# A change to a kernel

A Trainium2 kernel in raw Bass. Each change is traced through the code before it is run; then its result is given, and at the end why.

## The inputs

From the reference program:

~~~python
D_MODEL = 1024
BATCH = 1
SEQ = 512
DEPTH = 2
N_MIXERS = 2
EPS = 1e-6
SSM_EXPAND = 2
SSM_D_INNER = SSM_EXPAND * D_MODEL
SSM_HEAD_DIM = 64
SSM_HEADS = SSM_D_INNER // SSM_HEAD_DIM
SSM_GROUPS = 8
SSM_HEADS_PER_GROUP = SSM_HEADS // SSM_GROUPS
SSM_STATE = 128
SSM_CONV = 4
SSM_CHUNK = 128
SSM_BC_DIM = SSM_GROUPS * SSM_STATE
SSM_CONV_DIM = SSM_D_INNER + 2 * SSM_BC_DIM
SSM_IN_DIM = SSM_D_INNER + SSM_CONV_DIM + SSM_HEADS
ATT_HEAD_DIM = 64
ATT_Q_HEADS = D_MODEL // ATT_HEAD_DIM
ATT_KV_HEADS = 4
ATT_GQA = ATT_Q_HEADS // ATT_KV_HEADS
ATT_WIDTH = ATT_Q_HEADS * ATT_HEAD_DIM
ATT_KV_WIDTH = ATT_KV_HEADS * ATT_HEAD_DIM
ATT_IN_DIM = 2 * ATT_WIDTH + 2 * ATT_KV_WIDTH
WINDOW = 128
ATT_BLOCK = 128
ROPE_THETA = 500000.0
ROPE_DIM = ATT_HEAD_DIM // 4
N_SSM_LAYERS = (DEPTH + 1) // 2
N_ATT_LAYERS = DEPTH // 2
CHUNK = 64
D_CONV = D_MODEL // 2
N_CONV_GROUPS = 4
CONV_WIDTH = 31
D_POOL = D_MODEL // 2
POOL_WINDOWS = (2, 4, 8, 16)
HG_HEADS = 8
HG_DV = HG_DK
def setup_inputs(seed=0):
    out = dict(first_inputs(seed))
    for name, value in second_inputs(seed + 1).items():
        if name != "x":
            out[name + "_2"] = value
    return out
def setup_inputs(seed=0):
    import zlib
    import numpy as np
    out = dict(_drawn_inputs(seed))
    spreads = {}
    factors = {'att_sinks': 6.453,
     'cp_dw_b_2': 8.0,
     'cp_ln_g_2': 3.464,
     'cp_ln_b_2': 8.0,
     'cp_pool_scale_2': 2.769,
     'hg_gn_g_2': 3.843}
    for name, (base, spread) in spreads.items():
        noise = np.random.default_rng([zlib.crc32(name.encode()), seed]).standard_normal(out[name].shape)
        drawn = base * np.exp(spread * noise) if base else spread * noise
        out[name] = __import__('jax').numpy.asarray(drawn.astype(out[name].dtype))
    for name, factor in factors.items():
        out[name] = (out[name] * factor).astype(out[name].dtype)
    return out
~~~

## The kernel

This version passes the check below. Parts that the changes do not touch are left out, as marked.

~~~python
from contextlib import ExitStack
import concourse.bass as bass
import numpy as np
from concourse import mybir
ALU = mybir.AluOpType
ACT = mybir.ActivationFunctionType
AX = mybir.AxisListType
F32 = mybir.dt.float32
F32R = mybir.dt.float32r
I32 = mybir.dt.int32
U32 = mybir.dt.uint32
P = 128
L = 512
D = 1024
KT = D // P
NCH = L // P
EPS = 1e-6
SI = 2048
# ... lines 19 to 21 left out
HD = 64
SB0, SC0, SDT0 = 2 * SI, 2 * SI + 1024, 2 * SI + 2048
TAPS = 4
KVH = 4
CW = 31
# ... lines 27 to 32 left out
HP = P // 2
DFF = 2816
FT = DFF // P
UC = 256
LEAD = {"ssm": 2, "att": 2, "cp": 2, "up0": 1, "hg": 1, "up1": 1}
HALVES = 4
# ... lines 39 to 47 left out
P_CONVW, P_DW = 0, 128
P_PRE, P_POST, P_CONVB, P_GATE, P_MIX, P_FFN, P_FINAL, P_GN = 256, 272, 288, 320, 336, 352, 368, 376
P_DWB, P_LNG, P_LNB, P_PSC, P_LB, P_SKIP = 384, 388, 392, 396, 400, 416
# ... lines 51 to 84 left out
        self.tiles, self.first, self.last = tiles, first, last
        self.cols = max(c + n for c, _, n in pieces)
def plan(w):
    units, phases = [], {}
    state = {"tile": 0}
    def add(name, weight, columns, shares):
        u0, t0 = len(units), state["tile"]
# ... lines 92 to 96 left out
        lo, hi, a, b = phases.get(name, (u0, None, t0, None))
        phases[name] = (lo, len(units), a, state["tile"])
# ... lines 99 to 133 left out
def build(nc, x, positions, pre_norm, post_norm, ssm_w_in, ssm_conv_w, ssm_conv_b, ssm_dt_bias,
# ... lines 135 to 138 left out
    units, phases = plan({
        "ssm_in": ssm_w_in[0], "ssm_out": ssm_w_out[0], "att_in": att_w_in[0], "att_out": att_w_out[0],
        "cp_in": cp_w_in[0], "cp_out": cp_w_out[0], "hg_in": hg_w_in[0], "hg_out": hg_w_out[0],
        "w1": [ffn_w1[0], ffn_w1[1]], "w3": [ffn_w3[0], ffn_w3[1]], "w2": [ffn_w2[0], ffn_w2[1]]})
# ... lines 143 to 148 left out
    def tiles_of(name):
        return range(phases[name][2], phases[name][3])
# ... lines 151 to 153 left out
        first = range(u0, u0 + LEAD.get(name, 0))
# ... lines 155 to 161 left out
    def end_of(name):
        return unit_end[phases[name][1] - 1]
    split0, n = {}, 0
    for name, count in (("pre0", KT), ("y", 16), ("pre1", KT), ("att", KT), ("pre2", KT), ("cp", KT),
# ... lines 166 to 173 stand in the diff
        def sem(name):
            return ctx.enter_context(nc.semaphore(name))
        cst = sb("cst", [P, C_N])
        ones = sb("ones", [P, P])
        prm = sb("prm", [P, 4 * P])
        eps_col = sb("eps_col", [P, 1])
        xT = sb("xT", [P, KT, L])
        hh_at = nc.sbuf_base() if callable(nc.sbuf_base) else nc.sbuf_base
        hh = sb("hh", [P, KT, L], F32R)
        hl = sb("hl", [P, KT, L], F32R)
# ... lines 184 to 186 left out
        sq = sb("sq", [P, 2, L])
        val = sb("val", [P, 2, L])
        root = sb("root", [P, L])
        rstd = sb("rstd", [P, L])
        sqsum = sb("sqsum", [P, L])
# ... lines 192 to 197 left out
            def take(self, name, shape, dt=F32):
                size = 4
                for d in shape[1:]:
                    size *= d
                t = nc.alloc_sbuf_tensor_at(name, shape, dt, offset=a0 + self.at)
                self.at += -(-size // 32) * 32
                assert self.at <= arena_bytes, (name, self.at)
                return t
        ident = cst[:, C_ID:C_ID + P]
        R = Region()
# ... lines 208 to 210 left out
        R = Region()
# ... lines 212 to 227 left out
        R = Region(after_y - 12 * 2048)
        dtmp = [R.take(f"m_dt{i}", [SH, L]) for i in range(10)]
        acs = R.take("m_acs", [SH, L])
        hcol = R.take("m_hcol", [SH, 4])
# ... lines 232 to 238 stand in the diff
        yo_a = nc.alloc_sbuf_tensor_at("a_yo", [P, KT, L], F32, offset=a0 + R.at)
# ... lines 240 to 244 left out
        kd = R.take("a_kd", [P, 2, 2, L])
# ... lines 246 to 253 left out
        R = Region(2048)
        trig = [R.take(f"a_trig{i}", [P, L]) for i in range(3)]
        R = Region()
# ... lines 257 to 264 left out
        ub = R.take("c_u", [P, 4, 16 + L])
# ... lines 266 to 271 left out
        R = Region()
        gh = R.take("f_h", [P, FT, L], F32R)
        gl = R.take("f_l", [P, FT, L], F32R)
        rows_out = nc.alloc_sbuf_tensor_at("rows_out", [P, NCH, D], F32, offset=hh_at)
        R = Region()
        hoh = R.take("h_oh", [P, KT, L], F32R)
# ... lines 278 to 282 left out
        hg = R.take("h_g", [P, 3, L])
        XL = R.take("h_x", [P, 3, L])
        SM = R.take("h_sm", [P, 2, L])
# ... lines 286 to 292 left out
        gp = [ctx.enter_context(nc.psum_tensor(f"gp{i}", [P, L], F32)) for i in range(4)]
        mp = [ctx.enter_context(nc.psum_tensor(f"mp{i}", [P, L], F32)) for i in range(4)]
# ... lines 295 to 299 left out
        gemm_part = sem("gemm_part")
        bank_read = [sem(f"bank_read{i}") for i in range(4)]
        value_ready, hi_ready, split_done = sem("value_ready"), sem("hi_ready"), sem("split_done")
        sq_ready, sq_added, sum_ready, rstd_ready = (sem(s) for s in ("sq_ready", "sq_added", "sum_ready", "rstd_ready"))
# ... lines 304 to 317 left out
        bc_ready, e_ready, seg_ready, dec_ready, gc_ready = (sem(s) for s in (
# ... lines 319 to 325 stand in the diff
        s_ready, s_read, m_ready, p_ready, pn_ready, pt_turned, pt_copied, pv_done = (sem(s) for s in (
# ... lines 327 to 347 left out
        def tile_whole(eng, t):
            eng.wait_ge(gemm_part, part_end[t])
        def tile_taken(eng, t):
            eng.wait_ge(bank_read[t % 4], t // 4 + 1)
        def out_tile(name, k):
            return phases[name][2] + k
        in_names = ["ssm", "att", "cp", "up0", "hg", "up1"]
        out_names = ["ssm_out", "att_out", "cp_out", "down0", "hg_out", "down1"]
# ... lines 356 to 362 left out
        norm_cols = (P_PRE, P_PRE + KT, P_MIX, P_FFN, P_MIX + KT, P_FFN + KT, P_FINAL)
# ... lines 364 to 396 left out
        def _(sp):
# ... lines 398 to 402 left out
            for q, (u, i) in enumerate(halves):
# ... lines 404 to 415 left out
                dst = stage[:, s, 0:(kb - ka) * un.cols].rearrange("p (k n) -> p k n", k=kb - ka)
                for c, n0, w in un.pieces:
                    src = un.w[(un.k0 + ka) * P:(un.k0 + kb) * P, n0:n0 + w].rearrange("(k p) n -> p k n", p=P)
                    sp.dma_start(dst[:, :, c:c + w], src).then_inc(landed[s], 16)
            for c in range(NCH):
                sp.wait_ge(odd_ready if c % 2 else even_ready, c // 2 + 1)
# ... lines 422 to 431 stand in the diff
            return dp[:, g, :] if g < 2 else sig[:, g - 2, :]
        @block.gpsimd
        def _(pool):
            count = [0] * HALVES
            for q, (u, i) in enumerate(halves):
                un, s = units[u], q % HALVES
# ... lines 438 to 448 left out
                if q < EARLY:
                    pool.wait_ge(hi_done, q + 1)
                    pool.tensor_tensor(wl[:, s, part], stage[:, s, part], wh[:, s, part].bitcast(F32),
                                       ALU.subtract).then_inc(early_split, 1)
                    continue
                pool.tensor_scalar(wl[:, s, part], stage[:, s, part], -1.0, 1.0, ALU.mult,
# ... lines 455 to 466 stand in the diff
                q = place[u, half]
# ... lines 468 to 472 left out
            def weights_at(u, k):
                un, half = units[u], int(k >= units[u].kt // 2)
# ... lines 475 to 486 stand in the diff
                            weights_whole(u, k // (KT // 2))
                        for m, t in enumerate(units[u].tiles):
                            if k == 0 and t >= 4:
                                pe.wait_ge(bank_read[t % 4], t // 4)
                            cols = slice(m * P, (m + 1) * P)
                            bank = gp[t % 4]
                            pe.matmul(bank[:, :], wvh[:, cols], hi(k), start=(k == 0), stop=False)
                            pe.matmul(bank[:, :], wvl[:, cols], hi(k), start=False, stop=False)
                            mm = pe.matmul(bank[:, :], wvh[:, cols], lo(k), start=False, stop=(k == KT - 1))
                            if k == KT // 2 - 1 and t == units[u].tiles[-1]:
# ... lines 497 to 503 stand in the diff
                for u in range(u0 + lead, u1):
                    un = units[u]
                    for m, t in enumerate(un.tiles):
                        bank = gp[t % 4]
                        if m == 0:
                            weights_whole(u, 0)
                        if un.first and t >= 4:
                            pe.wait_ge(bank_read[t % 4], t // 4)
                        for k in range(un.kt):
                            if k == un.kt // 2:
                                yield
                                if m == 0:
                                    weights_whole(u, 1)
                            kk = un.k0 + k
                            if t == t0:
                                pe.wait_ge(split_done, split(kk) + 1)
                            cols = slice(m * P, (m + 1) * P)
                            start = un.first and k == 0
                            stop = un.last and k == un.kt - 1
                            wvh, wvl = weights_at(u, k)
                            pe.matmul(bank[:, :], wvh[:, cols], hi(kk), start=start, stop=False)
                            pe.matmul(bank[:, :], wvl[:, cols], hi(kk), start=False, stop=False)
                            mm = pe.matmul(bank[:, :], wvh[:, cols], lo(kk), start=False, stop=stop)
                            if k == un.kt // 2 - 1 and m == len(un.tiles) - 1:
# ... lines 528 to 536 stand in the diff
                        pass
                else:
# ... lines 539 to 546 stand in the diff
                if k % 2 == 0:
# ... lines 548 to 564 left out
            def mamba():
# ... lines 566 to 616 left out
                def y_tile(g, t):
# ... lines 618 to 621 left out
                    for c in range(NCH):
                        s = slice(c * P, (c + 1) * P)
                        for j in range(2):
                            h = 2 * t + j
                            mm = pe.matmul(mp[t][j * HD:(j + 1) * HD, s], xdt[:, c, h * HD:(h + 1) * HD], G[:, h, s],
                                           start=True, stop=(c == 0))
                        for j in range(2 if c else 0):
                            h = 2 * t + j
                            mm = pe.matmul(mp[t][j * HD:(j + 1) * HD, s], Hs[:, c - 1, h * HD:(h + 1) * HD],
                                           EC[:, h, s], start=False, stop=True)
                    mm.then_inc(y_ready, 1)
                gran_out = granules("ssm_out", lambda k: (hh if k < KT else hl)[:, k % KT, :],
                                    lambda k: yl[:, k, :], lambda k: split0["y"] + k)
                for g in range(SG + 1):
                    def mix(slot):
                        if g == 0:
                            if slot == 5:
# ... lines 639 to 654 left out
                    for slot in range(6):
                        if g < SG and (g or slot > 1):
                            run(gran, 2)
                        mix(slot)
                        if g == SG:
                            run(gran_out, (2, 4, 4, 4, 4, 4)[slot])
# ... lines 661 to 670 stand in the diff
                        if j < 2 and h:
# ... lines 672 to 674 left out
                        src = qraw[:, j, :] if j < 2 else kvraw[:, :]
# ... lines 676 to 706 left out
                def pv(h, i):
# ... lines 708 to 714 stand in the diff
                                           vt[:, h % 2, n - 1 + half, :], pT[:, i % 2, j, half, :],
                                           start=(half == 0 or n == 0), stop=(half == 1))
                    mm.then_inc(pv_done, 1)
                gran_out = granules("att_out", lambda k: oh[:, k, :], lambda k: ol[:, k, :],
                                    lambda k: split0["att"] + k)
                for h in range(KVH + 1):
                    for k in range(11):
                        if h < KVH:
                            run(gran, (2, 1, 1, 1, 1, 1, 1, 1, 0, 1, 0)[k])
# ... lines 724 to 735 left out
                        rotate(h, (2,))
# ... lines 737 to 743 stand in the diff
                    if t >= 2:
                        pe.wait_ge(conv_ready, t - 1)
                    for m in range(8):
                        for b in range(SHIFTS):
                            mm = pe.matmul(mp[t % 2][b * CB:(b + 1) * CB, :], taps[:, m, t, b, :],
                                           shifted[t % 3][:, b, m * SHIFTS:m * SHIFTS + L],
                                           start=(m == 0), stop=(m == 7))
                    mm.then_inc(conv_whole, 1)
                run(gran, 16)
                convolve(0)
                run(gran, 4)
                convolve(1)
                run(gran)
                convolve(2)
                pe.wait_ge(poolw_landed, 16)
# ... lines 759 to 765 stand in the diff
                pe.wait_ge(conv_ready, 3)
                for t in range(4):
                    if t == 3:
                        pe.wait_ge(conv_ready, 4)
                    mm = pe.matmul(mp[0][:, :], ones[:, :], acc[:, t, :], start=(t == 0), stop=(t == 3))
                mm.then_inc(mean_ready, 1)
                gran = granules("cp_out", lambda k: ch[:, k, :], lambda k: cl[:, k, :],
                                lambda k: split0["cp"] + (k + 4) % KT)
                run(gran, 3)
                for t in range(4):
                    pe.wait_ge(lsq_ready, t + 1)
                    pe.matmul(mp[1][:, :], ones[:, :], sq[:, t % 2, :], start=(t == 0),
                              stop=(t == 3)).then_inc(var_ready, 1)
                run(gran)
# ... lines 780 to 789 left out
            def hgrn():
# ... lines 791 to 800 left out
                        tile_taken(pe, tiles_of("hg")[0] + 8 * (n // 2) + j)
# ... lines 802 to 838 left out
                    tile_taken(pe, tiles_of("hg")[0] + 8 * p + 4 + j)
# ... lines 840 to 883 left out
# ... lines 884 to 890 stand in the diff
                    mm = pe.transpose(mp[k % 2][:, c * P:(c + 1) * P], val[:, k % 2, c * P:(c + 1) * P], ident)
# ... lines 892 to 894 left out
            conv_pool()
# ... lines 896 to 902 stand in the diff
        @block.scalar
        def _(act):
            steps = [0]
            def step(ins):
                ins.then_inc(act_step, 1)
                steps[0] += 1
# ... lines 909 to 920 stand in the diff
                else:
# ... lines 922 to 950 stand in the diff
                for k in range(KT):
# ... lines 952 to 962 stand in the diff
# ... lines 963 to 966 left out
            def mamba():
# ... lines 968 to 971 left out
                act.activation(u[:, :], u[:, :], ACT.Identity, bias=hcol[:, 0:1]).then_inc(dt_read, 1)
# ... lines 973 to 1014 left out
                def decay_between(g, h):
                    act.wait_ge(seg_ready, 4 * g + h + 1)
                    act.activation(G[:, h, :], G[:, h, :], ACT.Exp, scale=-1.0).then_inc(dec_ready, 1)
                def gate_square(g, t):
                    n = 2 * g + t
                    act.wait_ge(yg_ready, n + 1)
                    act.activation(sq[:, t, :], val[:, t, :], ACT.Square).then_inc(gsq_ready, 1)
# ... lines 1022 to 1028 stand in the diff
                    p = g - 1
                    for slot in range(6):
# ... lines 1031 to 1053 left out
                        if g < SG:
# ... lines 1055 to 1058 left out
                            if slot == 4:
# ... lines 1060 to 1069 stand in the diff
                def gate(h, j):
                    tile_taken(act, tiles_of("att")[0] + 5 * h + 3 + j)
# ... lines 1072 to 1082 left out
                def copy_p(h, i):
# ... lines 1084 to 1087 left out
                    act.activation(pT[:, i % 2, :, k0:, :],
                                   mp[2][:, :].rearrange("p (j k i) -> p j k i", j=2, k=2)[:, :, k0:, :],
                                   ACT.Copy).then_inc(pt_copied, 1)
# ... lines 1091 to 1093 left out
                for h in range(KVH + 1):
                    for k in range(12):
                        if h:
                            if 0 <= k - 2 < 8:
# ... lines 1098 to 1109 stand in the diff
                def shift(t):
# ... lines 1111 to 1117 left out
                def add_bias(t):
                    act.wait_ge(conv_whole, t + 1)
                    act.activation(acc[:, t, :], mp[t % 2][:, :], ACT.Identity,
                                   bias=prm[:, P_DWB + t:P_DWB + t + 1]).then_inc(conv_ready, 1)
# ... lines 1122 to 1129 left out
                add_bias(0)
# ... lines 1131 to 1137 stand in the diff
                                   scale=prm[:, P_PSC + g:P_PSC + g + 1]).then_inc(value_ready, 1)
                    act.wait_ge(value_ready, n0 + g + 1)
                    act.activation(ch[:, 4 + g, :], ub[:, g, 16:], ACT.Copy).then_inc(hi_ready, 1)
                add_bias(3)
                for t in range(4):
# ... lines 1143 to 1145 left out
                    act.activation(sq[:, t % 2, :], acc[:, t, :], ACT.Square).then_inc(lsq_ready, 1)
                load_ln()
                act.wait_ge(var_ready, 4)
                inverse_root(mp[1], 4 * P, lrstd[:, :]).then_inc(lrstd_ready, 1)
                for t in range(4):
                    act.wait_ge(ln_ready, t + 1)
                    act.activation(acc[:, t, :], acc[:, t, :], ACT.Silu,
                                   bias=prm[:, P_LNB + t:P_LNB + t + 1]).then_inc(value_ready, 1)
# ... lines 1154 to 1166 stand in the diff
                act.activation(lbc[:, 0:2, :], lbc[:, 0:2, :], ACT.Exp).then_inc(lb_exp, 1)
                t0 = tiles_of("hg")[0]
                def take(p, j):
                    if j in (2, 3):
                        v, f, done = hb[:, p % 2, j - 2, :], ACT.Sigmoid, fsig_ready
                    elif j >= 6:
                        v, f, done = hg[:, (2 * p + j - 6) % 3, :], ACT.Silu, hgate_ready
                    else:
                        return
                    tile_taken(act, t0 + 8 * p + j)
                    act.activation(v, v, f).then_inc(done, 1)
# ... lines 1178 to 1202 left out
                def copy_vt(p, j):
# ... lines 1204 to 1206 left out
                    act.activation(hvt[:, p % 2, j, :], mp[2][:, :], ACT.Copy).then_inc(vt_ready, 1)
                def head_square(n):
# ... lines 1209 to 1211 left out
                    act.activation(sq[:, n % 2, :], mp[3][:, :], ACT.Square).then_inc(hsq_ready, 1)
                def head_root(n):
                    act.wait_ge(hsum_ready, n + 1)
                    if n:
# ... lines 1216 to 1222 stand in the diff
                        if p:
# ... lines 1224 to 1247 left out
            def last_norm():
# ... lines 1249 to 1255 stand in the diff
                load_ln()
                act.wait_ge(sum_ready, r + 1)
                step(act.activation(root[:, 0:NCH], mp[3][:, 0:NCH], ACT.Ln, bias=eps_col[:, 0:1], scale=1.0 / D))
                after()
                act.activation(rstd[:, 0:NCH], root[:, 0:NCH], ACT.Exp, scale=-0.5).then_inc(rstd_ready, 1)
                act.wait_ge(rstd_ready, r + 1)
                for c in (1, 3):
                    act.activation(rows_out[:, c, :], rows_out[:, c, :], ACT.Copy,
                                   scale=rstd[:, c:c + 1]).then_inc(odd_ready, 1)
# ... lines 1265 to 1277 left out
        def _(dve):
            steps = [0]
            def step(ins):
                ins.then_inc(dve_step, 1)
                steps[0] += 1
                return steps[0]
            def after(n=None):
                dve.wait_ge(dve_step, steps[0] if n is None else n)
            def value_slot(n):
                if n >= 2:
                    dve.wait_ge(split_done, n - 1)
                return val[:, n % 2, :]
            def low(n, hi, lo):
                dve.wait_ge(hi_ready, n + 1)
                dve.tensor_tensor(lo, val[:, n % 2, :], hi.bitcast(F32), ALU.subtract).then_inc(split_done, 1)
            def value_of_x(v, k):
                x_wait(dve, v, k)
                col = norm_cols[v] + k
                dve.tensor_scalar(value_slot(split0[f"pre{v}"] + k), xT[:, k, :], prm[:, col:col + 1], None,
                                  ALU.mult).then_inc(value_ready, 1)
# ... lines 1298 to 1312 stand in the diff
                    if k < KT:
# ... lines 1314 to 1321 stand in the diff
                dve.wait_ge(x_turned, k + 1)
                dve.tensor_copy(xT[:, k, :], mp[1 + k % 2][:, :]).then_inc(x_tile, 1)
# ... lines 1324 to 1326 left out
            dve.tensor_copy(prm[:, 2 * P:3 * P], mp[0][:, 2 * P:3 * P]).then_inc(prm_ready, 1)
# ... lines 1328 to 1335 left out
            def mamba():
# ... lines 1337 to 1341 left out
                def take(g, j):
                    t, n = ssm0 + 6 * g + j, 4 * g + j
                    tile_whole(dve, t)
                    if j >= 4:
                        if g:
                            dve.wait_ge(yg_ready, 2 * g - 5 + j)
                        dst = sz[:, j - 4, :]
                    else:
                        if n >= 2:
                            dve.wait_ge(conv_done, n - 1)
                        dst = raw[:, n % 2, TAPS - 1:]
                    dve.tensor_tensor(dst, gp[t % 4][:, :], rstd[:, :], ALU.mult).then_inc(bank_read[t % 4], 1)
# ... lines 1354 to 1472 left out
                for g in range(SG + 1):
                    p = g - 1
                    for slot in range(6):
# ... lines 1476 to 1506 left out
                        if g == SG:
                            for k in y_split[slot]:
# ... lines 1509 to 1529 stand in the diff
                    after()
                    step(dve.tensor_scalar(posf[:, :], posf[:, :], cst[:, C_INV:C_INV + 1], None, ALU.mult))
                    after()
                    for dst, shift in ((sinT, 0.0), (cosT, 0.25)):
                        step(dve.tensor_scalar(t0[:, :], posf[:, :], 0.15915494309189535, shift, ALU.mult, ALU.add))
# ... lines 1535 to 1585 left out
                def take(h, j):
                    t = tiles_of("att")[0] + 5 * h + j
                    tile_whole(dve, t)
                    if h:
                        dve.wait_ge(qk_ready, h)
                    dst = qraw[:, j, :] if j < 2 else kvraw[:, :] if j == 2 else sgate[:, h % 2, j - 3, :]
                    dve.tensor_tensor(dst, gp[t % 4][:, :], rstd[:, :], ALU.mult).then_inc(bank_read[t % 4], 1)
                def rope(h, tiles):
                    t0 = tiles_of("att")[0] + 5 * h
# ... lines 1595 to 1617 left out
                for h in range(KVH + 1):
                    for k in range(12):
# ... lines 1620 to 1637 left out
                        if h < KVH and k == 10:
                            if h == 0:
                                dve.wait_ge(sin_done, 1)
# ... lines 1641 to 1651 stand in the diff
                x_wait(dve, 6, k)
                if k >= 2:
                    dve.wait_ge(out_turned, k - 1)
                else:
                    dve.wait_ge(split_done, n - 1)
                dve.tensor_scalar(val[:, k % 2, :], xT[:, k, :], prm[:, P_FINAL + k:P_FINAL + k + 1], None,
                                  ALU.mult).then_inc(value_ready, 1)
            def add_to_x(name, v):
                for k in range(KT + 1):
                    if k < KT:
                        t = out_tile(name, k)
                        tile_whole(dve, t)
                        dve.tensor_tensor(xT[:, k, :], gp[t % 4][:, :], xT[:, k, :], ALU.add).then_inc(bank_read[t % 4], 1)
                        if v == 6:
                            out_value(k)
                        else:
                            value_of_x(v, k)
                    if k > 0:
                        if v == 6:
# ... lines 1671 to 1678 stand in the diff
                for b in (2, 3):
# ... lines 1680 to 1685 stand in the diff
                                           eye[:, :].unsqueeze(1).unsqueeze(1).to_broadcast([P, 8, SHIFTS, CB]),
# ... lines 1687 to 1693 stand in the diff
                        dst = ub[:, i - 8, 16:]
                    elif i % 4 < 2:
                        dst = sig[:, j, :]
                    else:
                        dst = apad[:, 2 * half + j, CW - 1:CW - 1 + L]
                    tile_whole(dve, t0 + i)
                    dve.tensor_tensor(dst, gp[(t0 + i) % 4][:, :], rstd[:, :], ALU.mult).then_inc(bank_read[(t0 + i) % 4], 1)
# ... lines 1701 to 1770 left out
            def hgrn():
                t0 = tiles_of("hg")[0]
# ... lines 1773 to 1788 left out
                def take(p, j):
                    t, b = t0 + 8 * p + j, p % 2
                    tile_whole(dve, t)
                    if j < 6:
                        if p >= 2:
                            dve.wait_ge(ho_ready, 2 * (p - 1))
                        dst = (hq, hb, hvt)[j // 2][:, b, j % 2, :]
                    else:
                        dst = hg[:, (2 * p + j - 6) % 3, :]
                    dve.tensor_tensor(dst, gp[t % 4][:, :], rstd[:, :], ALU.mult).then_inc(bank_read[t % 4], 1)
# ... lines 1799 to 1916 left out
# ... lines 1917 to 1924 stand in the diff
            ffn(0, 3)
            dve.wait_ge(rstd_ready, pre_round[4] + 1)
            hgrn()
            dve.wait_ge(rstd_ready, pre_round[5] + 1)
            ffn(1, 5)
            dve.wait_ge(rstd_ready, pre_round[6] + 1)
# ... lines 1931 to 1954 left out
~~~

## The check

Each version is built for the chip and then run in the instruction-level simulator with its race detector on. The run must end, and the outputs must be finite and agree with the reference within bounds. A version can fail by a data race, a semaphore race, a deadlock, NaN or inf, wrong values, a read of memory that it has not written, or a refusal by the build. The simulator fills memory that was never written with NaN and refuses most reads of bytes that still belong to an earlier tile.

## Change 1, to the kernel above

~~~diff
--- before.py
+++ after.py
@@ -166,8 +166,14 @@
                         ("pre3", KT), ("up0", FT), ("pre4", KT), ("hg", KT), ("pre5", KT), ("up1", FT), ("out", 0)):
         split0[name] = n
         n += count
+    unvalued = [split0[f"pre{v}"] for v in range(3)]
+    value0 = {name: n - KT * sum(u < n for u in unvalued) for name, n in split0.items()}
     y_split = [range(0, 4), range(4, 8), range(8, 10), range(10, 12), range(12, 13), range(13, 14)]
     pre_round, post_round = [0, 2, 4, 5, 6, 7, 8], [1, 3]
+    direct = (1, 2, 3, 4)
+    own_eps = post_round[0]
+    def adds_before(r):
+        return sum(KT - 1 - (i in direct) + (i == own_eps) for i in range(r))
     with ExitStack() as ctx:
         def sb(name, shape, dt=F32):
             return ctx.enter_context(nc.sbuf_tensor(name, shape, dt))
@@ -232,7 +238,7 @@
         yl = nc.alloc_sbuf_tensor_at("m_yl", [P, 16, L], F32R, offset=a0)
         R = Region(after_y)
         yo_m = R.take("m_yo", [P, KT, L])
-        rg = R.take("m_rg", [P, L])
+        geps = R.take("m_geps", [P, L])
         R = Region()
         oh = R.take("a_oh", [P, KT, L], F32R)
         ol = R.take("a_ol", [P, KT, L], F32R)
@@ -319,7 +325,7 @@
             "bc_ready", "e_ready", "seg_ready", "dec_ready", "gc_ready"))
         st_ready, h_ready, y_ready, y_read, yg_ready, gsq_ready = (sem(s) for s in (
             "st_ready", "h_ready", "y_ready", "y_read", "yg_ready", "gsq_ready"))
-        gate_sq, gate_sum, gate_rstd = (sem(s) for s in ("gate_sq", "gate_sum", "gate_rstd"))
+        gate_sq, gate_sum, gate_eps = (sem(s) for s in ("gate_sq", "gate_sum", "gate_eps"))
         posi_landed, trig_ready, sin_done = sem("posi_landed"), sem("trig_ready"), sem("sin_done")
         rot_read = sem("rot_read")
         rot_ready, v_turned, qk_ready = sem("rot_ready"), sem("v_turned"), sem("qk_ready")
@@ -422,10 +428,10 @@
                 sp.dma_start(out[0, c * P:(c + 1) * P, :], rows_out[:, c, :]).then_inc(out_landed, 16)
             sp.wait_ge(out_landed, 16 * NCH)
         def add_square(eng, r, k):
-            if k:
+            if 0 < k < KT - (r in direct):
                 eng.wait_ge(sq_ready, KT * r + k + 1)
-                n = (KT - 1) * r + k - 1
-                if k > 1:
+                n = adds_before(r) + (r == own_eps) + k - 1
+                if n > adds_before(r):
                     eng.wait_ge(sq_added, n)
                 eng.tensor_tensor(sqsum[:, :], sqsum[:, :], sq[:, k % 2, :], ALU.add).then_inc(sq_added, 1)
         def window_out(g):
@@ -455,12 +461,6 @@
                                    ALU.mult).then_inc(neg_done, 1)
                 pool.wait_ge(neg_done, q + 1 - EARLY)
                 pool.dma_start(wl[:, s, part], stage[:, s, part], accum_op=ALU.add).then_inc(lo_landed[s], 16)
-                if i == 0:
-                    continue
-                for v, name in ((1, "att"), (2, "cp")):
-                    if u == phases[name][0] + 1:
-                        for k in range(1, KT):
-                            add_square(pool, pre_round[v], k)
         @block.tensor
         def _(pe):
             def weights_whole(u, half):
@@ -475,12 +475,14 @@
                 ka, kb = rows_of(u, half)
                 s, at = place[u, half] % HALVES, (k - ka) * un.cols
                 return wh[:, s, at:at + un.cols], wl[:, s, at:at + un.cols]
-            def granules(name, hi, lo, split, lead=0, after_first=None, ahead=None):
+            def granules(name, hi, lo, split, lead=0, after_first=None, ahead=None, sum_early=False):
                 u0, u1, t0, _ = phases[name]
                 for k in range(KT if lead else 0):
                     if ahead:
                         ahead(k)
                     pe.wait_ge(split_done, split(k) + 1)
+                    if sum_early and k == KT - 1:
+                        after_first()
                     for u in range(u0, u0 + lead):
                         wvh, wvl = weights_at(u, k)
                         if k in (0, KT // 2):
@@ -497,7 +499,7 @@
                                 mm.then_inc(first_used, 1)
                             if k == KT - 1:
                                 mm.then_inc(gemm_part, 1)
-                            if k == KT - lead and t == t0 and after_first:
+                            if k == KT - lead and t == t0 and after_first and not sum_early:
                                 after_first()
                             if k >= KT - 2:
                                 yield
@@ -528,9 +530,9 @@
                                 mm.then_inc(first_used, 1)
                         mm.then_inc(gemm_part, 1)
                         yield
-            def h_granules(name, norm, lead=0, after_first=None, ahead=None):
+            def h_granules(name, norm, lead=0, after_first=None, ahead=None, sum_early=False):
                 return granules(name, lambda k: hh[:, k, :], lambda k: hl[:, k, :], lambda k: split0[norm] + k,
-                                lead, after_first, ahead)
+                                lead, after_first, ahead, sum_early)
             def run(gran, n=None):
                 if n is None:
                     for _ in gran:
@@ -539,8 +541,12 @@
                     for _ in range(n):
                         next(gran, None)
             def sum_squares(r):
-                pe.wait_ge(sq_added, (KT - 1) * (r + 1))
-                pe.matmul(mp[3][:, :], ones[:, :], sqsum[:, :], start=True, stop=True).then_inc(sum_ready, 1)
+                pe.wait_ge(sq_added, adds_before(r + 1))
+                mm = pe.matmul(mp[3][:, :], ones[:, :], sqsum[:, :], start=True, stop=r not in direct)
+                if r in direct:
+                    pe.wait_ge(sq_ready, KT * (r + 1))
+                    mm = pe.matmul(mp[3][:, :], ones[:, :], sq[:, (KT - 1) % 2, :], start=False, stop=True)
+                mm.then_inc(sum_ready, 1)
             def turn_x(k):
                 if k >= KT:
                     return
@@ -661,10 +667,10 @@
                 pe.wait_ge(gate_sq, 1)
                 pe.matmul(mp[3][:, :], ones[:, :], sqsum[:, :], start=True, stop=True).then_inc(gate_sum, 1)
                 run(gran_out)
-                pe.wait_ge(gate_rstd, 1)
+                pe.wait_ge(gate_eps, 1)
                 sum_squares(post_round[0])
             def attention():
-                gran = h_granules("att", "pre1", LEAD["att"], lambda: sum_squares(pre_round[1]))
+                gran = h_granules("att", "pre1", LEAD["att"], lambda: sum_squares(pre_round[1]), sum_early=True)
                 def rotate(h, tiles):
                     for j in tiles:
                         tile_taken(pe, tiles_of("att")[0] + 5 * h + j)
@@ -708,7 +714,7 @@
                     t, n = i // 4, i % 4
                     pe.wait_ge(pt_copied, 8 * h + i + 1)
                     if i in (0, 4) and 2 * h + i // 4:
-                        pe.wait_ge(value_ready, split0["att"] + 2 * h + i // 4)
+                        pe.wait_ge(value_ready, value0["att"] + 2 * h + i // 4)
                     for j in range(2):
                         for half in range(0 if n else 1, 2):
                             mm = pe.matmul(mp[3][j * HD:(j + 1) * HD, n * P:(n + 1) * P],
@@ -737,7 +743,7 @@
                 run(gran_out)
                 sum_squares(post_round[1])
             def conv_pool():
-                gran = h_granules("cp", "pre2", LEAD["cp"], lambda: sum_squares(pre_round[2]))
+                gran = h_granules("cp", "pre2", LEAD["cp"], lambda: sum_squares(pre_round[2]), sum_early=True)
                 def convolve(t):
                     pe.wait_ge(taps_ready, t + 1)
                     pe.wait_ge(shifts_landed[t], 16 * SHIFTS * SHIFTS)
@@ -759,7 +765,7 @@
                 for g in range(4):
                     pe.wait_ge(window_ready, g + 1)
                     if g >= 2:
-                        pe.wait_ge(value_ready, split0["cp"] + g - 1)
+                        pe.wait_ge(value_ready, value0["cp"] + g - 1)
                     pe.matmul(mp[2 + g % 2][:, :], poolw[:, g, :], window_out(g), start=True,
                               stop=True).then_inc(pool_ready, 1)
                 convolve(3)
@@ -884,7 +890,7 @@
                 head_sum(HH - 1)
                 run(gran_out)
             def turn_out(k):
-                pe.wait_ge(value_ready, split0["out"] + k + 1)
+                pe.wait_ge(value_ready, value0["out"] + k + 1)
                 if k >= 2:
                     pe.wait_ge(out_copied, k - 1)
                 for c in range(NCH):
@@ -896,7 +902,7 @@
             ffn(0, 3)
             hgrn()
             ffn(1, 5, turn_out)
-            pe.wait_ge(sq_added, (KT - 1) * (pre_round[6] + 1))
+            pe.wait_ge(sq_added, adds_before(pre_round[6] + 1))
             for c in range(NCH):
                 mm = pe.matmul(mp[3][:, c:c + 1], sqsum[:, c * P:(c + 1) * P], ones[:, 0:1], start=True, stop=True)
             mm.then_inc(sum_ready, 1)
@@ -909,12 +915,12 @@
                 return steps[0]
             def after(n=None):
                 act.wait_ge(act_step, steps[0] if n is None else n)
-            def high(n, dst):
-                act.wait_ge(value_ready, n + 1)
-                act.activation(dst, val[:, n % 2, :], ACT.Copy).then_inc(hi_ready, 1)
+            def high(name, k, dst):
+                act.wait_ge(value_ready, value0[name] + k + 1)
+                act.activation(dst, val[:, (split0[name] + k) % 2, :], ACT.Copy).then_inc(hi_ready, 1)
             def square(r, k, src):
                 if k:
-                    n = (KT - 1) * r + k - 2
+                    n = adds_before(r) + (r == own_eps) + k - 2
                     if n > 0:
                         act.wait_ge(sq_added, n)
                     dst = sq[:, k % 2, :]
@@ -922,29 +928,29 @@
                     if r:
                         act.wait_ge(sum_ready, r)
                     dst = sqsum[:, :]
-                act.activation(dst, src[:, k, :], ACT.Square).then_inc(sq_ready, 1)
+                act.activation(dst, src, ACT.Square).then_inc(sq_ready, 1)
             def load_ln():
                 act.preload_act_table_set("natural_log")
-            def inverse_root(bank, n, dst):
-                step(act.activation(root[:, :], bank[:, :], ACT.Ln, bias=eps_col[:, 0:1], scale=1.0 / n))
+            def inverse_root(bank, n, dst, eps=True):
+                if eps:
+                    step(act.activation(root[:, :], bank[:, :], ACT.Ln, bias=eps_col[:, 0:1], scale=1.0 / n))
+                else:
+                    step(act.activation(root[:, :], bank[:, :], ACT.Ln, scale=1.0 / n))
                 after()
                 return act.activation(dst, root[:, :], ACT.Exp, scale=-0.5)
             def take_rstd(r):
                 load_ln()
                 act.wait_ge(sum_ready, r + 1)
-                inverse_root(mp[3], D, rstd[:, :]).then_inc(rstd_ready, 1)
-            def post_norm_of(i, yo):
+                inverse_root(mp[3], D, rstd[:, :], r != own_eps).then_inc(rstd_ready, 1)
+            def post_norm_of(i):
                 for k in range(KT):
-                    tile_taken(act, out_tile(out_names[i], k))
-                    square(post_round[i], k, yo)
+                    t = out_tile(out_names[i], k)
+                    tile_whole(act, t)
+                    square(post_round[i], k, gp[t % 4][:, :])
                 take_rstd(post_round[i])
-            def value_of_x(v, k):
-                n = split0[f"pre{v}"] + k
+            def high_of_x(v, k):
                 w = prm[:, norm_cols[v] + k:norm_cols[v] + k + 1]
                 x_wait(act, v, k)
-                if n >= 2:
-                    act.wait_ge(split_done, n - 1)
-                act.activation(val[:, n % 2, :], xT[:, k, :], ACT.Copy, scale=w).then_inc(value_ready, 1)
                 act.activation(hh[:, k, :], xT[:, k, :], ACT.Copy, scale=w).then_inc(hi_ready, 1)
             def pre_norm_of(v):
                 r = pre_round[v]
@@ -952,11 +958,11 @@
                     if k == 0 and v:
                         h_free(act, v)
                     if v <= 2:
-                        value_of_x(v, k)
+                        high_of_x(v, k)
                     else:
-                        high(split0[f"pre{v}"] + k, hh[:, k, :])
+                        high(f"pre{v}", k, hh[:, k, :])
                     x_wait(act, v, k)
-                    square(r, k, xT)
+                    square(r, k, xT[:, k, :])
                 take_rstd(r)
             act.dma_start(ident, shape_const[:, C_ID:C_ID + P]).then_inc(const_landed, 16)
             load_norms(act)
@@ -1022,7 +1028,7 @@
                 def high_y(k):
                     if k == 0:
                         act.wait_ge(gemm_part, end_of("ssm"))
-                    act.wait_ge(value_ready, split0["y"] + k + 1)
+                    act.wait_ge(value_ready, value0["y"] + k + 1)
                     act.activation((hh if k < KT else hl)[:, k % KT, :], y[:, k, :], ACT.Copy).then_inc(hi_ready, 1)
                 act.wait_ge(prm_ready, 2)
                 for g in range(SG + 1):
@@ -1060,10 +1066,7 @@
                                 silu(g, 2)
                 for k in range(14, 16):
                     high_y(k)
-                load_ln()
-                act.wait_ge(gate_sum, 1)
-                inverse_root(mp[3], SI, rg[:, :]).then_inc(gate_rstd, 1)
-                post_norm_of(0, yo_m)
+                post_norm_of(0)
             def attention():
                 act.dma_start(posi[:, :], positions[0:1, :].to_broadcast([P, L])).then_inc(posi_landed, 16)
                 act.dma_start(sinks[:, :], att_sinks[0:1, :].to_broadcast([P, 16])).then_inc(posi_landed, 16)
@@ -1098,12 +1101,12 @@
                                 copy_p(h - 1, k - 2)
                             if k in (7, 11):
                                 n = 2 * (h - 1) + (k == 11)
-                                high(split0["att"] + n, oh[:, n, :])
+                                high("att", n, oh[:, n, :])
                             if k < 8:
                                 exps(h - 1, k)
                         if h < KVH and k in (7, 9):
                             gate(h, (k - 7) // 2)
-                post_norm_of(1, yo_a)
+                post_norm_of(1)
             def conv_pool():
                 act.dma_start(poolw[:, :, :], cp_pool_w[0].rearrange("g c d -> c g d")).then_inc(poolw_landed, 16)
                 t0 = tiles_of("cp")[0]
@@ -1131,7 +1134,7 @@
                 shift(3)
                 add_bias(1)
                 add_bias(2)
-                n0 = split0["cp"]
+                n0 = value0["cp"]
                 for g in range(4):
                     act.wait_ge(pool_ready, g + 1)
                     act.activation(ub[:, g, 16:], mp[2 + g % 2][:, :], ACT.Copy,
@@ -1154,13 +1157,13 @@
                     act.wait_ge(value_ready, n0 + 4 + t + 1)
                     act.activation(ch[:, t, :], acc[:, t, :], ACT.Copy).then_inc(hi_ready, 1)
             def ffn(i, v):
-                t0, n0 = tiles_of(f"up{i}")[0], split0[f"up{i}"]
+                t0 = tiles_of(f"up{i}")[0]
                 for n in range(FT // 2):
                     for j in range(2):
                         tile_taken(act, t0 + 4 * n + j)
                         act.activation(sq[:, j, :], sq[:, j, :], ACT.Silu).then_inc(silu_ready, 1)
                     for j in range(2):
-                        high(n0 + 2 * n + j, gh[:, 2 * n + j, :])
+                        high(f"up{i}", 2 * n + j, gh[:, 2 * n + j, :])
             def hgrn():
                 act.dma_start(lmask[:, :], level_mask).then_inc(mask_landed, 16)
                 act.wait_ge(lb_diff, 1)
@@ -1216,7 +1219,7 @@
                         act.wait_ge(hscaled, n)
                     inverse_root(mp[2], P, root[:, :]).then_inc(hrstd_ready, 1)
                 def head_high(n):
-                    high(split0["hg"] + n, hoh[:, n, :])
+                    high("hg", n, hoh[:, n, :])
                 for p in range(HH // 2 + 1):
                     for k in range(16):
                         n, s = 2 * (p - 1) + k // 8, k % 8
@@ -1249,7 +1252,7 @@
                 r = pre_round[6]
                 for k in range(KT):
                     x_wait(act, 6, k)
-                    square(r, k, xT)
+                    square(r, k, xT[:, k, :])
                     act.wait_ge(out_turned, k + 1)
                     act.activation(rows_out[:, :, k * P:(k + 1) * P],
                                    mp[k % 2][:, :].rearrange("p (c d) -> p c d", c=NCH), ACT.Copy).then_inc(out_copied, 1)
@@ -1298,15 +1301,21 @@
             def low_of_x(v, k):
                 if k == 0 and v:
                     h_free(dve, v)
-                low(split0[f"pre{v}"] + k, hh[:, k, :], hl[:, k, :])
+                n, col = split0[f"pre{v}"] + k, norm_cols[v] + k
+                if v <= 2:
+                    dve.wait_ge(hi_ready, n + 1)
+                    dve.scalar_tensor_tensor(hl[:, k, :], xT[:, k, :], prm[:, col:col + 1], hh[:, k, :].bitcast(F32),
+                                             ALU.mult, ALU.subtract).then_inc(split_done, 1)
+                else:
+                    low(n, hh[:, k, :], hl[:, k, :])
                 if v not in (1, 2):
                     add_square(dve, pre_round[v], k)
             def post_norm_of(i, yo):
                 v = i + 1
                 dve.wait_ge(rstd_ready, post_round[i] + 1)
                 n = [0] * KT
-                for k in range(KT + 2):
-                    if 0 < k <= KT:
+                for k in range(KT + 1):
+                    if k:
                         after(n[k - 1])
                         dve.tensor_tensor(xT[:, k - 1, :], xT[:, k - 1, :], yo[:, k - 1, :],
                                           ALU.add).then_inc(x_tile, 1)
@@ -1314,8 +1323,10 @@
                         col = P_POST + KT * i + k
                         n[k] = step(dve.scalar_tensor_tensor(yo[:, k, :], yo[:, k, :], prm[:, col:col + 1],
                                                              rstd[:, :], ALU.mult, ALU.mult))
-                    if k > 1:
-                        low_of_x(v, k - 2)
+                    if k > 2:
+                        add_square(dve, pre_round[v], k - 2)
+                    if k:
+                        low_of_x(v, k - 1)
             dve.memset(ones[:, :], 1.0)
             dve.memset(eps_col[:, :], EPS).then_inc(const_set, 1)
             def take_x(k):
@@ -1509,21 +1520,25 @@
                                 low_y(k)
                 for k in range(14, 16):
                     low_y(k)
-                dve.wait_ge(gate_rstd, 1)
+                dve.wait_ge(gate_sum, 1)
+                dve.tensor_scalar(geps[:, :], mp[3][:, :], EPS * (D / P) / SI, EPS * EPS * (D / P), ALU.mult,
+                                  ALU.add).then_inc(gate_eps, 1)
                 for k in range(KT):
                     t = out_tile("ssm_out", k)
-                    tile_whole(dve, t)
-                    dve.tensor_tensor(yo_m[:, k, :], gp[t % 4][:, :], rg[:, :], ALU.mult).then_inc(bank_read[t % 4], 1)
-                    if k:
-                        add_square(dve, post_round[0], k - 1)
-                add_square(dve, post_round[0], KT - 1)
+                    dve.wait_ge(sq_ready, KT * post_round[0] + k + 1)
+                    dve.tensor_copy(yo_m[:, k, :], gp[t % 4][:, :]).then_inc(bank_read[t % 4], 1)
+                    if k == 0:
+                        dve.wait_ge(gate_eps, 1)
+                        dve.tensor_tensor(sqsum[:, :], sqsum[:, :], geps[:, :], ALU.add).then_inc(sq_added, 1)
+                    add_square(dve, post_round[0], k)
                 post_norm_of(0, yo_m)
+            def attention_setup():
+                for b in range(2):
+                    step(dve.memset(kd[HD:, b, 0, :], 0.0))
+                    step(dve.memset(kd[0:HD, b, 1, :], 0.0))
             def attention():
                 parts = two_pi_parts()
                 posf, t0, t1 = trig[0], trig[1], trig[2]
-                for b in range(2):
-                    step(dve.memset(kd[HD:, b, 0, :], 0.0))
-                    step(dve.memset(kd[0:HD, b, 1, :], 0.0))
                 def tables():
                     dve.wait_ge(posi_landed, 32)
                     step(dve.tensor_copy(posf[:, :], posi[:, :]))
@@ -1641,11 +1656,9 @@
                             rope(h, (0, 1))
                 for k in range(KT):
                     t = out_tile("att_out", k)
-                    tile_whole(dve, t)
+                    dve.wait_ge(sq_ready, KT * post_round[1] + k + 1)
                     dve.tensor_copy(yo_a[:, k, :], gp[t % 4][:, :]).then_inc(bank_read[t % 4], 1)
-                    if k:
-                        add_square(dve, post_round[1], k - 1)
-                add_square(dve, post_round[1], KT - 1)
+                    add_square(dve, post_round[1], k)
                 post_norm_of(1, yo_a)
             def out_value(k):
                 n = split0["out"] + k
@@ -1671,8 +1684,7 @@
                             add_square(dve, pre_round[v], k - 1)
                         else:
                             low_of_x(v, k - 1)
-            def conv_pool():
-                t0 = tiles_of("cp")[0]
+            def conv_setup():
                 step(dve.memset(apad[:, :, 0:CW - 1], 0.0))
                 step(dve.memset(apad[:, :, CW - 1 + L:], 0.0))
                 step(dve.tensor_tensor(eye[:, :], ident[:, 0:CB], ident[:, CB:2 * CB], ALU.add))
@@ -1680,6 +1692,9 @@
                     after()
                     step(dve.tensor_tensor(eye[:, :], eye[:, :], ident[:, b * CB:(b + 1) * CB], ALU.add))
                 after()
+                step(dve.memset(ub[:, :, 0:16], 0.0))
+            def conv_pool():
+                t0 = tiles_of("cp")[0]
                 def tap_matrix(t):
                     cols = prm[:, P_DW:P_DW + P].rearrange("p (m r) -> p m r", m=8)[:, :, SHIFTS * t:SHIFTS * (t + 1)]
                     step(dve.tensor_tensor(taps[:, :, t, :, :],
@@ -1687,7 +1702,6 @@
                                            cols.unsqueeze(3).to_broadcast([P, 8, SHIFTS, CB]), ALU.mult))
                     after()
                     dve.memset(taps[P - CB:, 7, t, :, :], 0.0).then_inc(taps_ready, 1)
-                step(dve.memset(ub[:, :, 0:16], 0.0))
                 def take(i):
                     half, j = i // 4, i % 2
                     if i >= 8:
@@ -1917,8 +1931,10 @@
                 low(split0["hg"] + HH - 1, hoh[:, HH - 1, :], hol[:, HH - 1, :])
                 add_to_x("hg_out", 5)
             mamba()
+            attention_setup()
             dve.wait_ge(rstd_ready, pre_round[1] + 1)
             attention()
+            conv_setup()
             dve.wait_ge(rstd_ready, pre_round[2] + 1)
             conv_pool()
             dve.wait_ge(rstd_ready, pre_round[3] + 1)
~~~

### Trace

1. Hunks in order.
- `value0`, `direct`, `own_eps`, `adds_before`: new counts for `value_ready` and `sq_added`.
- `rg` becomes `geps`, same shape and place. Semaphore `gate_rstd` becomes `gate_eps`.
- `add_square`: skips tile 7 in direct rounds. The Pool's adds are removed.
- `granules`: `sum_early`.
- `sum_squares`: second matmul into `mp[3]` from `sq[:, 1]`.
- `pv`, pooling, `turn_out`, `high`, `high_y`: `value0` indices.
- Scalar: `inverse_root` without eps; `post_norm_of` squares `gp` directly; `high_of_x` writes no `val`.
- Vector: `low_of_x` by `scalar_tensor_tensor`; `post_norm_of` loop shortened and adding; `geps` arithmetic; `yo_m` by plain copy.
- Vector: `attention_setup` and `conv_setup` hoisted above `rstd_ready` waits.

2. Add counts. Rounds 0 to 8 contribute 7, 7 (7-1+1), 6, 6, 6, 7, 7, 7, 7. Thus `adds_before` for 1 to 9 is 7, 14, 20, 26, 32, 39, 46, 53, 60. Do the issued adds match? Round 1 has the eps add (8), then k=1..6 (9..14). Round 2 is fed by `post_norm_of(0)`: `k > 2` for k=3..8 gives tiles 1..6, reaching 20. Round 3 adds k=1..6 to 26; round 4, like round 2, to 32. `low_of_x` skips v=1 and 2, so nothing is added twice. The final wait is 60, and rounds 5 to 8 supply 28 after 32. The numbers agree.

3. Slot reuse of `sq`. In round 1, k=2 waits 7+1+0=8 and k=7 waits 13, which is the add of tile 5. In round 2, k=1 waits 13, yet slot 1 was last read by the tensor engine's direct matmul. The earlier k=0 waited `sum_ready >= 2`, incremented by that second matmul, so the read is finished. Round 3, k=7 waits 20+5=25, the fifth add. Each slot has its last reader behind a wait.

4. Does the direct sum accumulate properly? The first matmul has start=True and stop=False, the second start=False and stop=True, adjacent in the same full bank. `pe.wait_ge(sq_ready, KT * (r + 1))` gives 16, 24, 32, 40, covering tile 7. The increment sits on the second matmul. Tile 7 is missing from the adds and present here exactly once.

5. Removed `act.wait_ge(gate_sum, 1)`: can Scalar overwrite `sqsum` before the gate matmul reads it? `square(1, 0, ...)` now follows `tile_whole(act, t)` and `sum_ready >= 1`. The question is whether output tile 0 ends after the gate matmul in tensor order. The slot loop runs 2+4*5=22 granules before that matmul. The unit shares are left out, but the old code bounds them: tile 4 waits for `bank_read` of tile 0, which the old Vector gave only after `gate_rstd`, hence after the gate matmul. So the 22 granules touch only tiles 0..3. Two granules per unit tile make 8 per K share, so two shares (16) would have run on into tile 4; at least three exist. Tile 0 also waits for `split_done` of y 14 and 15, which Vector issues after its slot loop. With four shares tile 0's last part starts at granule 25, beyond 22. With three it would end at granule 18, during slot 4, when Vector has yet to split y 13..15. The printed schedule fits four shares. Matmuls complete in program order, so the `gemm_part` wait then covers the gate matmul. The plan lines are omitted, so this remains the weakest ordering.

6. The same chain covers `sq`: the gate adds precede `gate_sq`, which precedes the gate matmul, which precedes tile 0's completion.

7. Gate arithmetic. The wanted factor is rg times rsqrt(mean(G²)·rg² + eps), equal to rsqrt(mean(G²) + eps·(S/SI + eps)). The ones matmul sums 128 equal copies of `geps` and the Ln's scale divides by 1024, so each must be 8·(eps·S/SI + eps²). The code has `EPS * (D / P) / SI` and `EPS * EPS * (D / P)`, with D/P = 8. Ln then runs without eps for round 1 only. Values agree.

8. `geps` timing. Vector reads `mp[3]` after `gate_sum`; the tensor engine rewrites it after `gate_eps >= 1`. Vector waits `gate_eps` before reading `geps`. The eps add follows `sq_ready >= 9`, so `sqsum` holds tile 0's square; tile 1's add waits `sq_added >= 8`. The same-engine chain has its waits.

9. Bank sharing between Scalar and Vector. Scalar reads `gp[t % 4]` after `tile_whole`; Vector copies only after `sq_ready` 8+k+1 (24+k+1 in attention), so reads never coincide. `bank_read` comes from the copy, after both. Could this cycle? Scalar k=4 needs tile 4, which needs tile 0's bank copied, which needs square 0. k=3 needs add 1, which Vector makes at its k=1. The loop advances.

10. `post_norm_of(0)` against `pre_norm_of(1)`. Vector k=1 writes x0, then `low_of_x(1, 0)` waits for the high of x0, which needs just x0. At k=3, add 1 needs squares 0 and 1. At k=8, add 6 needs square 6, which waits add 4 (made at k=6); then low 7 follows high 7, which needs x7, written this iteration. No cycle. Scalar overwrites `rstd` after 20 adds, later than Vector's k=7 scaling.

11. `sum_early`: at k=7 the tensor engine has waited for split 7, then needs 20 adds and 24 squares; square 7 waits add 5. None needs the k=7 matmuls. `mp[3]` was read by Scalar before `rstd_ready`, on which those splits depend.

12. `low_of_x`: Vector's own `xT` write is made safe by the `hi_ready` wait, since Scalar read after `x_tile`. All operands are SBUF from partition 0. x·w minus the rounded high is the old remainder. Who wrote `val` is immaterial here, since nothing reads it for these tiles.

13. Value indices. Bases are y 8→0, att 32→16, cp 48→24, pre3 56→32. Twenty-four increments vanish, and printed waits use `value0`; parity and `split_done` keep `split0`. Omitted lines with a `value_ready` wait cannot be checked.

14. Hoisted setups. `attention_setup` writes `kd` after `post_norm_of(0)`; Vector has passed `rstd_ready >= 2`, behind every `ssm_out` matmul and Scalar's mamba work. `yo_m` is now read by Vector alone. `conv_setup` likewise follows `rstd_ready` of round 3, after the `att_out` matmuls that read `oh` and `ol`; `eye` keeps its `after()` chain. Neither memset meets a foreign reader.

15. Weighing: counts, algebra, bank order and progress close. The riskiest access is Scalar's first write of `sqsum` from `gp`, closed by `tile_whole(act, t)` together with the tensor engine's program order. The forecast is a pass, with doubt on omitted plan lines and unseen `value_ready` waits.

Verdict before the run: it passes the check (chance of passing: 83 in 100).

### Result

The version passed the check. It also gave the right result on a Trainium2 chip.

## Why change 1 passed

A near version failed with a data race:

~~~text
PsumBankConflict: PSUM bank conflict (core 0): Activation READ(gp1) and the earlier DVE READ(gp1) both use PSUM bank 1, partitions 0-31, and nothing orders them: the earlier instruction is DVE instruction #451 and engine Activation is only synchronized with DVE instructions through #449.
Prior Instruction I-15479 : DVE TensorCopy wait:S[gemm_part]>=62 out=[dt.float32@m_yo_80_set:[[4096, 128], [1, 512]]] in=[dt.float32@gp1_set:[[512, 128], [1, 512]]]  update:S[bank_read1]++1
[cut]
~~~

From that version to this one (the hunks that bear on the fault; one other is left out):

~~~diff
--- before.py
+++ after.py
@@ -476,5 +476,5 @@
                 s, at = place[u, half] % HALVES, (k - ka) * un.cols
                 return wh[:, s, at:at + un.cols], wl[:, s, at:at + un.cols]
-            def granules(name, hi, lo, split, lead=0, after_first=None, ahead=None, sum_early=False, squares=None):
+            def granules(name, hi, lo, split, lead=0, after_first=None, ahead=None, sum_early=False):
                 u0, u1, t0, _ = phases[name]
                 for k in range(KT if lead else 0):
@@ -512,6 +512,4 @@
                         if un.first and t >= 4:
                             pe.wait_ge(bank_read[t % 4], t // 4)
-                        if un.first and squares is not None and t - t0 >= 4:
-                            pe.wait_ge(sq_ready, KT * squares + t - t0 - 3)
                         for k in range(un.kt):
                             if k == un.kt // 2:
@@ -640,5 +638,5 @@
                     mm.then_inc(y_ready, 1)
                 gran_out = granules("ssm_out", lambda k: (hh if k < KT else hl)[:, k % KT, :],
-                                    lambda k: yl[:, k, :], lambda k: split0["y"] + k, squares=post_round[0])
+                                    lambda k: yl[:, k, :], lambda k: split0["y"] + k)
                 for g in range(SG + 1):
                     def mix(slot):
@@ -725,5 +723,5 @@
                     mm.then_inc(pv_done, 1)
                 gran_out = granules("att_out", lambda k: oh[:, k, :], lambda k: ol[:, k, :],
-                                    lambda k: split0["att"] + k, squares=post_round[1])
+                                    lambda k: split0["att"] + k)
                 for h in range(KVH + 1):
                     for k in range(11):
@@ -1528,9 +1526,8 @@
                 for k in range(KT):
                     t = out_tile("ssm_out", k)
-                    tile_whole(dve, t)
+                    dve.wait_ge(sq_ready, KT * post_round[0] + k + 1)
                     dve.tensor_copy(yo_m[:, k, :], gp[t % 4][:, :]).then_inc(bank_read[t % 4], 1)
                     if k == 0:
                         dve.wait_ge(gate_eps, 1)
-                        dve.wait_ge(sq_ready, KT * own_eps + 1)
                         dve.tensor_tensor(sqsum[:, :], sqsum[:, :], geps[:, :], ALU.add).then_inc(sq_added, 1)
                     add_square(dve, post_round[0], k)
@@ -1660,5 +1657,5 @@
                 for k in range(KT):
                     t = out_tile("att_out", k)
-                    tile_whole(dve, t)
+                    dve.wait_ge(sq_ready, KT * post_round[1] + k + 1)
                     dve.tensor_copy(yo_a[:, k, :], gp[t % 4][:, :]).then_inc(bank_read[t % 4], 1)
                     add_square(dve, post_round[1], k)
~~~

The easiest place to break was the output tile's PSUM bank, which now has two readers. Scalar squares `gp[t % 4]` straight from PSUM, and Vector copies the same bank to `yo_m` or `yo_a`. The skill's PSUM page says two engines on one bank and quadrant at once collide, reads against reads included.

In this version Vector waits `dve.wait_ge(sq_ready, KT * post_round[0] + k + 1)` before the copy, and `KT * post_round[1] + k + 1` in attention. `sq_ready` is raised by Scalar's own square of that tile, so the copy starts after it. `bank_read` comes from the copy, so the tensor engine rewrites the bank after both reads.

The near version had `tile_whole(dve, t)` there. Its message shows exactly that: a DVE `TensorCopy` into `m_yo` with `wait:S[gemm_part]>=62`, unordered against Activation's read of `gp1`. Both engines waited for the matmul, and neither waited for the other's read of the bank. Its extra `squares` wait on the tensor engine guarded reuse of the bank, not the two readers; with the Vector wait in place it is no longer needed.

The rule comes from the skill page and the message. The chip run of this version gave the right result; the near version on a chip is not run.

The trace in hindsight. Step 9 decided it: the copies run only after `sq_ready` 8+k+1 and 24+k+1, so reads never coincide.

Step 5 infers the unit shares of `ssm_out` from left-out plan lines ("The printed schedule fits four shares"); the pass supports the order it wanted, not that share count. Its phrase "two granules per unit tile make 8 per K share" assumes four tiles a unit, also left out. Step 13 left open unseen `value_ready` waits; the pass settles that none fails the check.

The recounted sums 7, 14, 20, 26, 32, 39, 46, 53, 60 hold, as do the value bases 0, 16, 24, 32.

To carry over. When a change makes a second engine read a PSUM bank that another engine already reads, check that one reader waits on the other's completion, not only on the matmul, and that the bank's release follows both.
